# A change to a kernel

A Trainium2 kernel in Tile for eight cores. Each change is traced through the code before it is run; then its result is given, and at the end why.

## The inputs

From the reference program:

~~~python
D_MODEL = 1024
BATCH = 1
SEQ = 512
DEPTH = 1
CHUNK = 64
PLE_DIM = 256
HEAD_DIM = 64
SWA_HEADS = 8
SWA_KV_HEADS = 2
SWA_GROUP = SWA_HEADS // SWA_KV_HEADS
WINDOW = 128
SWA_BLOCK = WINDOW
FOX_HEADS = 8
FOX_BLOCK = 128
D_FF = 4 * D_MODEL
N_BRANCH = 2
RMS_EPS = 1e-6
SWA_Q = SWA_HEADS * HEAD_DIM
SWA_KV = SWA_KV_HEADS * HEAD_DIM
FOX_W = FOX_HEADS * HEAD_DIM
GATE_W = N_BRANCH * D_MODEL
SPLIT_POINTS = tuple(np.cumsum([SWA_Q, SWA_KV, SWA_KV, FOX_W, FOX_W, FOX_W, FOX_HEADS]).tolist())
D_IN = SPLIT_POINTS[-1] + GATE_W
kernel_name = "hybrid_swa_sink_fox_gated_block"
_drawn_inputs = setup_float32
def setup_float32(seed: int = 0) -> dict:
    key = jax.random.key(0)
    ks = jax.random.split(key, 18)
    def dense(k, fan_in, fan_out):
        return jax.random.normal(k, (DEPTH, fan_in, fan_out), jnp.float32) * fan_in ** -0.5
    def gain(k, shape):
        return 1.0 + 0.02 * jax.random.normal(k, shape, jnp.float32)
    return {
        "x": jax.random.normal(ks[0], (BATCH, SEQ, D_MODEL), jnp.float32),
        "p": jax.random.normal(ks[1], (DEPTH, BATCH, SEQ, PLE_DIM), jnp.float32),
        "g_mix": gain(ks[2], (DEPTH, D_MODEL)),
        "w_in": dense(ks[3], D_MODEL, D_IN),
        "b_forget": 3.0 + 0.5 * jax.random.normal(ks[4], (DEPTH, FOX_HEADS), jnp.float32),
        "swa_sinks": 0.5 * jax.random.normal(ks[5], (DEPTH, SWA_HEADS), jnp.float32),
        "w_br_swa": dense(ks[6], SWA_Q, D_MODEL),
        "w_br_fox": dense(ks[7], FOX_W, D_MODEL),
        "w_mix_out": dense(ks[8], D_MODEL, D_MODEL),
        "g_mlp": gain(ks[9], (DEPTH, D_MODEL)),
        "w_ff1": dense(ks[10], D_MODEL, D_FF),
        "w_ff2": dense(ks[11], D_FF, D_MODEL),
        "g_ple": gain(ks[12], (DEPTH, D_MODEL)),
        "w_ple_gate": dense(ks[13], D_MODEL, D_MODEL),
        "w_ple_proj": dense(ks[14], PLE_DIM, D_MODEL),
        "g_final": gain(ks[15], (D_MODEL,)),
    }
def setup_float32(seed=0):
    import zlib
    import numpy as np
    out = dict(_drawn_inputs(seed))
    spreads = {}
    factors = {'g_mix': 7.913,
     'swa_sinks': 8.0,
     'g_mlp': 9.432,
     'g_ple': 200.0,
     'g_final': 23.847,
     'p': 8.0,
     'w_ple_gate': 8.0,
     'w_ple_proj': 8.0}
    for name, (base, spread) in spreads.items():
        noise = np.random.default_rng([zlib.crc32(name.encode()), seed]).standard_normal(out[name].shape)
        drawn = base * np.exp(spread * noise) if base else spread * noise
        out[name] = __import__('jax').numpy.asarray(drawn.astype(out[name].dtype))
    for name, factor in factors.items():
        out[name] = (out[name] * factor).astype(out[name].dtype)
    return out
def setup_inputs():
    return {k: jnp.asarray(v).astype(jnp.bfloat16) for k, v in setup_float32(0).items()}
~~~

## The kernel

This version passes the check below.

~~~python
import concourse.bass as bass
from concourse import mybir
from concourse.libnrt import PhysicalAddress, get_dma_mask_from_physical, logical_to_physical_core_id
from concourse.masks import make_identity
BF = mybir.dt.bfloat16
F16 = mybir.dt.float16
F32 = mybir.dt.float32
AF = mybir.ActivationFunctionType
ALU = mybir.AluOpType
AX = mybir.AxisListType
ET = mybir.EngineType
ALL8 = ("core_a", "core_b", "hbm")
GROUPS = [list(range(8))]
EPS = 1e-6
NEG = -1e30
LNEXP = "natural_log_exp_and_others"
SIGM = "sigmoid_and_others"
def input_shard_spec():
    return {
        "p": (None, None, ALL8, None),
        "x": (None, ALL8, None),
        "b_forget": (None, ALL8),
        "swa_sinks": (None, ALL8),
        "w_ff1": (None, None, ALL8),
        "w_ff2": (None, ALL8, None),
    }
def kernel(tc, ins, outs):
    nc = tc.nc
    with (
        tc.sbuf_pool(name="sb", bufs=1) as sb,
        tc.sbuf_pool(name="wk", bufs=3) as wk,
        tc.psum_pool(name="ps", bufs=1) as pp,
        tc.manual_schedule(engines={ET.PE, ET.Activation, ET.DVE, ET.SP}),
    ):
        body(tc, nc, ins, outs[0], sb, wk, pp)
def body(tc, nc, ins, out, sb, wk, pp):
    V, S, G, T, D = nc.vector, nc.scalar, nc.gpsimd, nc.tensor, nc.sync
    def psA(name, dt=F32, shape=(128, 512)):
        return pp.tile(list(shape), dt, name=name, tag="A", bufs=4)
    def psB(name, dt=F32, shape=(128, 512)):
        return pp.tile(list(shape), dt, name=name, tag="B", bufs=2)
    def psC(name, dt=F32, shape=(128, 512)):
        return pp.tile(list(shape), dt, name=name, tag="C", bufs=2)
    def after(later, earlier):
        tc.add_manual_dep(later.ins, earlier.ins.name,
                          mybir.DependencyInfo(mybir.DependencyClass.Sync, mybir.DependencyReason.DATA),
                          reason="order of loads")
        return later
    S.preload_act_table_set(LNEXP)
    xo = sb.tile([64, 1024], BF, name="xo")
    S.dma_start(out=xo[:], in_=ins["x"][0])
    graw = sb.tile([8, 4, 128], BF, name="graw")
    gnames = ("g_mix", "g_mlp", "g_ple", "g_final")
    def load_g(i):
        src = ins[gnames[i]][:] if i == 3 else ins[gnames[i]][0]
        return (S if i == 0 else D).dma_start(out=graw[:, i, :], in_=src.rearrange("(k p) -> k p", p=128))
    load_g(0)
    bfo = sb.tile([128, 1], BF, name="bfo")
    S.dma_start(out=bfo[:], in_=ins["b_forget"][:, :].to_broadcast([128, 1]))
    w_in = ins["w_in"][0].rearrange("(k p) n -> p k n", p=128)
    wf8 = sb.tile([128, 8, 8], BF, name="wf8")
    S.dma_start(out=wf8[:], in_=w_in[:, :, 2304:2312])
    wbr = sb.tile([128, 8, 1024], BF, name="wbr", tag="big16")
    def load_br(h):
        D.dma_start(out=wbr[0:64, h:h + 2, :], in_=ins["w_br_swa"][0, h * 64:(h + 2) * 64].rearrange("(h d) n -> d h n", d=64))
        D.dma_start(out=wbr[64:128, h:h + 2, :], in_=ins["w_br_fox"][0, h * 64:(h + 2) * 64].rearrange("(h d) n -> d h n", d=64))
    pid = D.partition_id()
    QA, QB, KA, KB = (sb.tile([128, 512], F16, name=nm) for nm in ("QA", "QB", "KA", "KB"))
    sph = sb.tile([128, 4, 128], F16, name="sph")
    vz = sb.tile([128, 4, 3, 64], F16, name="vz")
    sinkc = sb.tile([128, 1], BF, name="sinkc")
    G.memset(sinkc[:], 0.0)
    wq = sb.tile([128, 8, 128], BF, name="wq")
    wkk = sb.tile([128, 8, 128], BF, name="wkk")
    wv = sb.tile([128, 8, 128], BF, name="wv")
    wf = sb.tile([128, 8, 1], BF, name="wf")
    wg = sb.tile([128, 8, 256], BF, name="wg")
    kv = (pid // 4) * 64
    D.dma_start(out=wq[:, :, 0:64], in_=w_in[:, :, bass.ds(pid * 64, 64)])
    D.dma_start(out=wq[:, :, 64:128], in_=w_in[:, :, bass.ds(pid * 64 + 768, 64)])
    D.dma_start(out=wkk[:, :, 0:64], in_=w_in[:, :, bass.ds(kv + 512, 64)])
    D.dma_start(out=wkk[:, :, 64:128], in_=w_in[:, :, bass.ds(pid * 64 + 1280, 64)])
    zero = sb.tile([128, 512], BF, name="zero")
    V.memset(zero[:], 0.0)
    slopes = sb.tile([128, 8], F32, name="slopes")
    for h in range(8):
        V.memset(slopes[:, h:h + 1], 2.0 ** (-(h + 1)))
    pid_s = S.partition_id()
    myslope = sb.tile([128, 1], F32, name="myslope")
    S.copy(myslope[:], slopes[:, bass.ds(pid_s, 1)])
    onesb = sb.tile([128, 128], BF, name="onesb")
    V.memset(onesb[:], 1.0)
    eps = sb.tile([128, 1], F32, name="eps")
    V.memset(eps[:], EPS)
    ramp = sb.tile([128, 32], BF, name="ramp")
    V.tensor_tensor_scan(ramp[:], onesb[:, 0:32], zero[:, 0:32], 0.0, op0=ALU.add, op1=ALU.add)
    rampT = sb.tile([128, 32], BF, name="rampT")
    V.transpose(rampT[:], ramp[:])
    idb = sb.tile([128, 128], BF, name="idb")
    V.memset(idb[:], 0.0)
    for i in range(4):
        r = slice(32 * i, 32 * i + 32)
        V.tensor_tensor(idb[r, r], ramp[r, :], rampT[r, :], op=ALU.is_equal)
    def warm(n, w=512):
        t = psB("warm")
        for _ in range(n):
            T.matmul(t[:, 0:w], zero[:, 0:128], zero[:, 0:w], start=True, stop=True)
    warm(4)
    xops = [psA("xops", BF, (128, 4, 64)) for _ in range(2)]
    for k in range(8):
        T.transpose(xops[k // 4][:, k % 4, :], xo[:, k * 128:(k + 1) * 128], idb[0:64, 0:64])
    gps = psC("gps", BF, (128, 4, 8))
    gT = sb.tile([128, 32], F32, name="gT")
    T.transpose(gps[:, 0, :], graw[:, 0, :], idb[0:8, 0:8])
    V.tensor_copy(gT[:, 0:8], gps[:, 0, :])
    def gB(i, k0, k1, w=64):
        return gT[:, 8 * i + k0:8 * i + k1].unsqueeze(2).to_broadcast([128, k1 - k0, w])
    def rstd_tail(sp, nm):
        ln = sb.tile([128, 64], F32, name="ln" + nm)
        S.activation(ln[:], sp[:], AF.Ln, bias=eps[:], scale=1.0 / 1024)
        r = sb.tile([128, 64], F32, name="r" + nm)
        S.activation(r[:], ln[:], AF.Exp, scale=-0.5)
        return r
    def stat_mm(sp, sq, k0, k1):
        for k in range(k0, k1):
            T.matmul(sp[:], onesb[:], sq[:, k, :], start=k == 0, stop=k == 7)
    H = ((0, 4), (4, 8))
    PIECES = ((0, 1), (1, 3), (3, 8))
    def norm_mul(nm, hg, r):
        u = []
        for i, (a, b) in enumerate(PIECES):
            t = sb.tile([128, b - a, 64], F16, name=f"{nm}{i}")
            last = V.tensor_tensor(t[:], hg[:, a:b, :], r[:].unsqueeze(1).to_broadcast([128, b - a, 64]), op=ALU.mult)
            u.append(t)
        return u, last
    def gather_u(u, nm, tag):
        res = []
        for i, (a, b) in enumerate(PIECES):
            t = sb.tile([128, b - a, 8, 64], F16, name=f"{nm}{i}", tag=f"{tag}{i}")
            with tc.collective(replica_groups=GROUPS, shared_outs=[t[:]], sems=1, stream=f"{nm}{i}") as cc:
                (recv,) = cc.sems
                inc = cc.remote_dma_broadcast_einops(t[:], u[i][:], remote_sem=recv, repeat="R p k f -> S p k R f")
                cc.wait_inc(recv, inc, acquire=[t[:]])
            res += [t[:, k] for k in range(b - a)]
        return res
    sq1 = sb.tile([128, 8, 64], BF, name="sq1")
    xg = sb.tile([128, 8, 64], F32, name="xg")
    ssp1 = psC("ssp1", F32, (128, 64))
    for i, (a, b) in enumerate(H):
        S.activation(sq1[:, a:b], xops[i][:], AF.Square)
        V.tensor_tensor(xg[:, a:b], xops[i][:], gB(0, a, b), op=ALU.mult)
        if i == 0:
            warm(1, 128)
        stat_mm(ssp1, sq1, a, b)
    r1 = rstd_tail(ssp1, "1")
    S.copy(wf[:], wf8[:, :, bass.ds(pid_s, 1)])
    u1, last_u1 = norm_mul("u1", xg, r1)
    warm(5)
    ua = gather_u(u1, "ua", "ug")
    def load_w(t, ap, k0, k1, dep=None):
        r = ap.rearrange("(k p) n -> p k n", p=128)
        i = D.dma_start(out=t[:, k0:k1, :], in_=r[:, k0:k1, :])
        if dep is not None:
            after(i, dep)
    after(D.dma_start(out=wv[:, :, 0:64], in_=w_in[:, :, bass.ds(kv + 640, 64)]), last_u1)
    D.dma_start(out=wv[:, :, 64:128], in_=w_in[:, :, bass.ds(pid * 64 + 1792, 64)])
    D.dma_start(out=sinkc[0:1, :], in_=ins["swa_sinks"][:, :])
    for i in range(2):
        D.dma_start(out=wg[:, i * 4:i * 4 + 4, :], in_=w_in[:, i * 4:i * 4 + 4, bass.ds(pid * 256 + 2312, 256)])
    for i in range(1, 4):
        load_g(i)
    po = sb.tile([64, 256], BF, name="po")
    D.dma_start(out=po[:], in_=ins["p"][0, 0])
    for h in range(0, 8, 2):
        load_br(h)
    wmix = sb.tile([128, 8, 1024], BF, name="wmix")
    for k in range(0, 6):
        load_w(wmix, ins["w_mix_out"][0], k, k + 1)
    tri = sb.tile([128, 512], F16, name="tri")
    G.memset(tri[:], 1.0)
    G.affine_select(out=tri[:], in_=tri[:], compare_op=ALU.is_ge, fill=0.0, base=0,
                    pattern=[[1, 512]], channel_multiplier=-1)
    cmask = sb.tile([128, 128], BF, name="cmask")
    G.memset(cmask[:], 0.0)
    G.affine_select(out=cmask[:], in_=cmask[:], compare_op=ALU.is_ge, fill=NEG, base=0,
                    pattern=[[-1, 128]], channel_multiplier=1)
    dist = sb.tile([128, 256], F32, name="dist")
    G.iota(dist[:], [[-1, 256]], base=128, channel_multiplier=1, allow_small_or_imprecise_dtypes=True)
    idh = sb.tile([128, 128], F16, name="idh")
    V.tensor_copy(idh[:], idb[:])
    dmask = sb.tile([128, 256], BF, name="dmask")
    V.scalar_tensor_tensor(dmask[:], dist[:], -1.0, dist[:], op0=ALU.mult, op1=ALU.min)
    V.memset(dmask[0:64, 192:256], NEG)
    V.memset(dmask[64:128, 0:64], NEG)
    dslope = sb.tile([128, 128], BF, name="dslope")
    V.tensor_scalar(dslope[:], idb[:], myslope[:], None, op0=ALU.mult)
    losel = sb.tile([64, 1], F32, name="losel")
    V.memset(losel[:], 0.0)
    V.memset(losel[0:2, :], -1.0)
    V.memset(losel[0:1, :], 0.0)
    V.memset(sph[:], 0.0)
    G.memset(QB[0:64, :], 0.0)
    G.memset(QB[0:3, :], 1.0)
    G.memset(QA[64:128, :], 0.0)
    G.memset(KA[64:128, :], 0.0)
    G.memset(vz[:, :, 1, :], 0.0)
    LAND = ((1, 2), (2, 4), (4, 6), (6, 8))
    land = [sb.tile([64, b - a, 1024], BF, name=f"land{a}") for a, b in LAND]
    for t in land:
        G.memset(t[:], 0.0)
    qp = psA("qp")
    kp = psA("kp")
    def qk_mm(w, p, k0, k1):
        for k in range(k0, k1):
            T.matmul(p[:], w[:, k, :], ua[k], start=k == 0, stop=k == 7)
    def f_mm():
        for t in range(4):
            for k in range(8):
                T.matmul(fps[:, t:t + 1], ua[k][:, 2 * t:2 * t + 2, :], wf[:, k, :], start=k == 0, stop=k == 7)
    vps = []
    def v_mm(i):
        p = psB("vps", F32, (128, 2, 128))
        for t in range(2):
            for k in range(8):
                T.matmul(p[:, t, :], ua[k][:, 4 * i + 2 * t:4 * i + 2 * t + 2, :], wv[:, k, :], start=k == 0, stop=k == 7)
        vps.append(p)
    def evac_half(eng, t, p, r, sc=1.0):
        r = slice(64 * r, 64 * r + 64)
        if eng is S:
            S.activation(t[r, :], p[r, :], AF.Copy, scale=sc)
        else:
            V.tensor_scalar(t[r, :], p[r, :], sc, None, op0=ALU.mult)
    fps = psC("fps", F32, (128, 4))
    lf, na, sp = (sb.tile([128, 4], F32, name=nm) for nm in ("lf", "na", "sp"))
    def sp_in():
        V.tensor_scalar(lf[:], fps[:], bfo[:], None, op0=ALU.add)
        V.scalar_tensor_tensor(na[:], lf[:], -1.0, lf[:], op0=ALU.mult, op1=ALU.min)
    def sp_act():
        S.activation(na[:], na[:], AF.Exp)
        S.activation(na[:], na[:], AF.Ln, bias=1.0)
    def sp_hi():
        V.scalar_tensor_tensor(sp[:], lf[:], 0.0, na[:], op0=ALU.min, op1=ALU.subtract)
        V.tensor_scalar(sph[:, :, 0:2], sp[:].unsqueeze(2).to_broadcast([128, 4, 2]), -1.0, None, op0=ALU.mult)
        V.scalar_tensor_tensor(sph[:, :, 2], sp[:], -1.0, sph[:, :, 0], op0=ALU.mult, op1=ALU.subtract)
    def v_out(eng, i):
        (S.copy if eng is S else V.tensor_copy)(vz[:, 2 * i:2 * i + 2, 0:3:2, :],
                                                vps[i][:].rearrange("p t (h d) -> p t h d", h=2))
    cps = psC("cps")
    chi = sb.tile([64, 512], F16, name="chi")
    def dec_mm():
        for t in range(4):
            T.matmul(cps[:, t * 128:512], sph[:, t, :], tri[:, 0:512 - t * 128], start=t == 0, stop=t == 3)
    def c_hi():
        S.copy(chi[:], cps[0:64, :])
    def c_lo():
        V.scalar_tensor_tensor(KB[0:64, :], chi[:], losel[:], cps[0:64, :], op0=ALU.mult, op1=ALU.add)
    oT = psC("oT")
    oS = sb.tile([128, 512], F16, name="oS")
    gsend = sb.tile([128, 2, 512], F16, name="gsend")
    class Unit:
        def __init__(self, half, n):
            self.half, self.n = half, n
            self.kb0 = (n - 1 if n else 0) if half == 0 else 0
            self.nk = n + 1 - self.kb0
            self.w = self.nk * 128
        def scores(self):
            qs = slice(self.n * 128, (self.n + 1) * 128)
            ks = slice(self.kb0 * 128, (self.n + 1) * 128)
            w = self.w
            s = self.s = psA("s")
            if self.half == 0:
                T.matmul(s[:, 0:w], QA[:, qs], KA[:, ks], start=True, stop=False)
                T.matmul(s[:, 0:w], dslope[:], dmask[:, 256 - w:256], start=False, stop=True)
                T.matmul(s[:, w:w + 1], onesb[:], sinkc[:], start=True, stop=True)
                self.we = w + 1
            else:
                T.matmul(s[:, 0:w], QB[:, qs], KB[:, ks], start=True, stop=False)
                T.matmul(s[:, w - 128:w], idb[:], cmask[:], start=False, stop=True)
                self.we = w
        def rmax(self):
            self.nm = wk.tile([128, 1], F32, name="nm", bufs=6)
            V.tensor_reduce(self.nm[:], self.s[:, 0:self.we], axis=AX.X, op=ALU.max, negate=True)
        def exp(self):
            self.P = wk.tile([128, 513], F16, name="P", bufs=6)
            self.rs = wk.tile([128, 1], F32, name="rs", bufs=6)
            S.activation(self.P[:, 0:self.we], self.s[:, 0:self.we], AF.Exp, bias=self.nm[:], accum_out=self.rs[:])
        def diag(self):
            rc = wk.tile([128, 1], F32, name="rc", bufs=6)
            V.reciprocal(rc[:], self.rs[:])
            self.dr = wk.tile([128, 128], F16, name="dr", bufs=6)
            V.tensor_scalar(self.dr[:], idh[:], rc[:], None, op0=ALU.mult)
        def trans(self):
            self.pt = psB("pt")
            for j in range(self.nk):
                T.matmul(self.pt[:, j * 128:(j + 1) * 128], self.P[:, j * 128:(j + 1) * 128], self.dr[:], start=True, stop=True)
        def evac(self, eng):
            self.PT = wk.tile([128, 512], F16, name="PT", bufs=8)
            (S.copy if eng is S else V.tensor_copy)(self.PT[:, 0:self.w], self.pt[:, 0:self.w])
        def pv(self):
            h, n = self.half, self.n
            for j in range(self.nk):
                T.matmul(oT[:, n * 128:(n + 1) * 128], vz[:, self.kb0 + j, h:h + 2, :],
                         self.PT[:, j * 128:(j + 1) * 128], start=False, stop=False, skip_group_check=True)
    gall = sb.tile([128, 2, 8, 64], F16, name="gall")
    def gate_act(b, gp):
        r = S.activation(gsend[:, b, :], gp[:], AF.Sigmoid)
        dst = gall[:, b]
        with tc.collective(replica_groups=GROUPS, shared_outs=[dst], sems=1, stream=f"g{b}") as cc:
            (recv,) = cc.sems
            inc = cc.remote_dma_broadcast_einops(dst, gsend[:, b, :], remote_sem=recv, rearrange="R p (S f) -> S p R f")
            cc.wait_inc(recv, inc, acquire=[dst])
        return r
    A = [Unit(0, n) for n in range(4)]
    B = [Unit(1, n) for n in range(4)]
    T.matmul(oT[:], zero[:, 0:128], zero[:], start=True, stop=False, skip_group_check=True)
    gp = [psC("gp0"), None]
    def gate_part(b, k0, k1):
        if gp[b] is None:
            gp[b] = psA("gp1")
        for k in range(k0, k1):
            T.matmul(gp[b][:], wg[:, k, b * 128:(b + 1) * 128], ua[k], start=k == 0, stop=k == 7)
    qk_mm(wkk, kp, 0, 1)
    qk_mm(wq, qp, 0, 1)
    qk_mm(wq, qp, 1, 3)
    qk_mm(wkk, kp, 1, 3)
    f_mm()
    qk_mm(wkk, kp, 3, 8)
    sp_in()
    sp_act()
    sp_hi()
    qk_mm(wq, qp, 3, 8)
    evac_half(S, KB, kp, 1)
    evac_half(V, KA, kp, 0)
    dec_mm()
    evac_half(S, QA, qp, 0, 0.125)
    evac_half(V, QB, qp, 1, 0.125)
    v_mm(0)
    c_hi()
    c_lo()
    A[3].scores()
    v_out(S, 0)
    A[1].scores()
    A[3].rmax()
    B[2].scores()
    A[1].rmax()
    B[1].scores()
    A[3].exp()
    v_mm(1)
    B[2].rmax()
    A[1].exp()
    B[1].rmax()
    B[2].exp()
    A[3].diag()
    B[3].scores()
    A[1].diag()
    B[1].exp()
    A[2].scores()
    B[2].diag()
    A[1].trans()
    v_out(S, 1)
    gate_part(1, 0, 2)
    B[3].rmax()
    B[2].trans()
    A[1].evac(V)
    A[0].scores()
    B[3].exp()
    gate_part(1, 2, 4)
    B[1].diag()
    A[2].rmax()
    B[2].evac(S)
    B[1].trans()
    B[0].scores()
    B[3].diag()
    A[1].pv()
    A[2].exp()
    gate_part(0, 0, 2)
    B[0].rmax()
    B[1].evac(V)
    B[0].exp()
    B[3].trans()
    A[2].diag()
    A[3].trans()
    A[0].rmax()
    gate_part(0, 2, 4)
    B[3].evac(S)
    A[3].evac(V)
    B[2].pv()
    B[0].diag()
    A[0].exp()
    A[2].trans()
    A[3].pv()
    B[0].trans()
    A[0].diag()
    gate_part(0, 4, 6)
    A[2].evac(S)
    B[0].evac(S)
    A[0].trans()
    A[2].pv()
    B[0].pv()
    B[3].pv()
    A[0].evac(S)
    B[1].pv()
    V.tensor_copy(oS[:, 128:512], oT[:, 128:512])
    gate_part(0, 6, 8)
    A[0].pv()
    S.preload_act_table_set(SIGM)
    last_o = V.tensor_copy(oS[:, 0:128], oT[:, 0:128])
    oall = sb.tile([128, 8, 64], F16, name="oall")
    with tc.collective(replica_groups=GROUPS, shared_outs=[oall[:]], sems=1, stream="o") as cc:
        (recv,) = cc.sems
        inc = cc.remote_dma_broadcast_einops(oall[:], oS[:], remote_sem=recv, rearrange="R p (S f) -> S p R f")
        cc.wait_inc(recv, inc, acquire=[oall[:]])
    last_g = gate_act(0, gp[0])
    gate_part(1, 4, 8)
    last_g = gate_act(1, gp[1])
    S.preload_act_table_set(LNEXP)
    for k in range(6, 8):
        load_w(wmix, ins["w_mix_out"][0], k, k + 1, last_g if k == 6 else None)
    mp = []
    def mp_init(i):
        a, b = H[i]
        p = psB("mp", F32, (128, 4, 64))
        T.matmul(p[:], zero[:, 0:128], zero[:, 0:256], start=True, stop=False, skip_group_check=True)
        for m in range(a, b):
            T.matmul(p[:, m - a, :], xo[:, m * 128:(m + 1) * 128], idb[0:64, 0:64], start=False, stop=False, skip_group_check=True)
        mp.append(p)
    mp_init(0)
    t1 = sb.tile([128, 8, 64], F16, name="t1")
    t2 = sb.tile([128, 8, 64], F16, name="t2")
    mixed = sb.tile([128, 8, 64], F16, name="mixed")
    for a, b in H:
        ya = psA("ya", F32, (128, 4, 64))
        yb = psA("yb", F32, (128, 4, 64))
        for m in range(a, b):
            ms = slice(m * 128, (m + 1) * 128)
            for h in range(8):
                T.matmul(ya[:, m - a, :], wbr[0:64, h, ms], oall[0:64, h, :], start=h == 0, stop=h == 7)
                T.matmul(yb[:, m - a, :], wbr[64:128, h, ms], oall[64:128, h, :], start=h == 0, stop=h == 7)
        def by_core(t):
            return t.rearrange("p (r b) f -> p r b f", b=2)
        gv = gall[:].rearrange("p b r f -> p r b f")
        V.tensor_tensor(by_core(t1[:, a:b]), by_core(ya[:]), gv[:, a // 2:b // 2], op=ALU.mult)
        V.tensor_tensor(by_core(t2[:, a:b]), by_core(yb[:]), gv[:, 4 + a // 2:4 + b // 2], op=ALU.mult)
        V.tensor_tensor(mixed[:, a:b], t1[:, a:b], t2[:, a:b], op=ALU.add)
    def proj64(p, w, src, k0, k1, m0=0, m1=8):
        for m in range(m0, m1):
            for k in range(k0, k1):
                T.matmul(p[:, m - m0, :], w[:, k, m * 128:(m + 1) * 128], src[:, k, :], start=k == k0, stop=k == k1 - 1)
    w1 = sb.tile([128, 8, 512], BF, name="w1")
    for k in range(0, 8, 2):
        load_w(w1, ins["w_ff1"][0], k, k + 2, last_g if k == 0 else None)
    wproj = sb.tile([128, 2, 1024], BF, name="wproj")
    load_w(wproj, ins["w_ple_proj"][0], 0, 2)
    mp_init(1)
    gps = psC("gps2", BF, (128, 3, 8))
    for i in range(3):
        T.transpose(gps[:, i, :], graw[:, 1 + i, :], idb[0:8, 0:8])
    V.tensor_copy(gT[:, 8:32], gps[:])
    pops = psC("pops", BF, (128, 2, 64))
    for k in range(2):
        T.transpose(pops[:, k, :], po[:, k * 128:(k + 1) * 128], idb[0:64, 0:64])
    poT = sb.tile([128, 2, 64], BF, name="poT")
    V.tensor_copy(poT[:], pops[:])
    def mix_mm(i, k0, k1):
        a, b = H[i]
        for m in range(a, b):
            for k in range(k0, k1):
                T.matmul(mp[i][:, m - a, :], wmix[:, k, m * 128:(m + 1) * 128], mixed[:, k, :], start=False, stop=False,
                         skip_group_check=True)
    h1 = sb.tile([128, 8, 64], F32, name="h1")
    hg1 = sb.tile([128, 8, 64], F32, name="hg1")
    sq2 = sb.tile([128, 8, 64], BF, name="sq2")
    ssp2 = psC("ssp2", F32, (128, 64))
    mix_mm(0, 0, 4)
    mix_mm(1, 0, 4)
    mix_mm(0, 4, 8)
    mix_mm(1, 4, 8)
    for i, (a, b) in enumerate(H):
        S.activation(sq2[:, a:b], mp[i][:], AF.Square)
        V.tensor_tensor(hg1[:, a:b], mp[i][:], gB(1, a, b), op=ALU.mult)
        stat_mm(ssp2, sq2, a, b)
    r2 = rstd_tail(ssp2, "2")
    u2, last_u2 = norm_mul("u2", hg1, r2)
    for i, (a, b) in enumerate(H):
        S.copy(h1[:, a:b], mp[i][:])
    ub = gather_u(u2, "ub", "ug")
    w2 = sb.tile([128, 4, 1024], BF, name="w2")
    for k in range(4):
        load_w(w2, ins["w_ff2"][0], k, k + 1, last_u2 if k == 0 else None)
    wple = sb.tile([128, 8, 1024], BF, name="wple", tag="big16")
    for k in range(8):
        load_w(wple, ins["w_ple_gate"][0], k, k + 1)
    pjp = psC("pjp", F32, (128, 8, 64))
    for m in range(8):
        for k in range(2):
            T.matmul(pjp[:, m, :], wproj[:, k, m * 128:(m + 1) * 128], poT[:, k, :], start=k == 0, stop=k == 1)
    pj = sb.tile([128, 8, 64], F32, name="pj")
    S.copy(pj[:], pjp[:])
    warm(2)
    aT = sb.tile([128, 4, 512], F16, name="aT")
    fp = [psA("fp") for _ in range(4)]
    for k0, k1 in ((0, 2), (2, 4)):
        for m in range(4):
            for k in range(k0, k1):
                T.matmul(fp[m][:], w1[:, k, m * 128:(m + 1) * 128], ub[k], start=k == 0, stop=False)
    for m in range(4):
        for k in range(4, 8):
            T.matmul(fp[m][:], w1[:, k, m * 128:(m + 1) * 128], ub[k], start=False, stop=k == 7)
        rl = wk.tile([128, 512], F16, name="rl")
        S.activation(rl[:], fp[m][:], AF.Relu, scale=1.0 / 16)
        V.tensor_tensor(aT[:, m, :], rl[:], rl[:], op=ALU.mult)
    CH = [(0, 2), (2, 4), (4, 6), (6, 7), (7, 8)]
    recvs = []
    h2 = sb.tile([128, 8, 64], F32, name="h2")
    hg2 = sb.tile([128, 8, 64], F32, name="hg2")
    sq3 = sb.tile([128, 8, 64], BF, name="sq3")
    ssp3 = psC("ssp3", F32, (128, 64))
    def ff2_mm(dp, m, k0, k1, t0=0, t1=512):
        for k in range(k0, k1):
            T.matmul(dp[:], w2[:, k, m * 128:(m + 1) * 128], aT[:, k, t0:t1], start=k == 0, stop=k == 3)
    def ff2_chunk(c):
        a, b = CH[c]
        n = b - a
        ds_ = wk.tile([128, n, 512], F16, name=f"ds{n}", bufs=3 if n == 2 else 2)
        if c == 4:
            for i, (f, t0) in enumerate(((V.tensor_copy, 0), (S.copy, 256))):
                dp = psA("dp", F32, (128, 256))
                ff2_mm(dp, a, 0, 4, t0, t0 + 256)
                f(ds_[:, 0, t0:t0 + 256], dp[:])
        elif c == 0:
            dps = [psA("dp") for _ in range(2)]
            for k0, k1 in ((0, 3), (3, 4)):
                for m in range(2):
                    ff2_mm(dps[m], m, k0, k1)
            V.tensor_copy(ds_[:, 0, :], dps[0][:])
            S.copy(ds_[:, 1, :], dps[1][:])
        else:
            for m in range(a, b):
                dp = psA("dp")
                ff2_mm(dp, m, 0, 4)
                if m % 2 or m == 6:
                    S.copy(ds_[:, m - a, :], dp[:])
                else:
                    V.tensor_copy(ds_[:, m - a, :], dp[:])
        dr_ = wk.tile([128, 8, n, 64], F16, name=f"drr{n}", bufs=3 if n == 2 else 2)
        with tc.collective(replica_groups=GROUPS, shared_outs=[dr_[:]], sems=1, stream=f"d{c}") as cc:
            (recv,) = cc.sems
            inc = cc.remote_dma_broadcast_einops(dr_[:], ds_[:], remote_sem=recv, rearrange="R p m (S f) -> S p R m f")
            cc.wait_inc(recv, inc, acquire=[dr_[:]])
        recvs.append(dr_)
    def sum_chunk(c):
        a, b = CH[c]
        sp2 = psB("sp2", F32, (128, b - a, 64))
        for r in range(8):
            T.matmul(sp2[:], idh[:], recvs[c][:, r, :, :], start=r == 0, stop=r == 7)
        V.scalar_tensor_tensor(h2[:, a:b, :], sp2[:], 256.0, h1[:, a:b, :], op0=ALU.mult, op1=ALU.add)
        S.activation(sq3[:, a:b], h2[:, a:b], AF.Square)
    for c in range(5):
        ff2_chunk(c)
    for c in range(4):
        sum_chunk(c)
    V.tensor_tensor(hg2[:, 0:4], h2[:, 0:4], gB(2, 0, 4), op=ALU.mult)
    sum_chunk(4)
    V.tensor_tensor(hg2[:, 4:8], h2[:, 4:8], gB(2, 4, 8), op=ALU.mult)
    stat_mm(ssp3, sq3, 0, 7)
    warm(1)
    stat_mm(ssp3, sq3, 7, 8)
    warm(4)
    r3 = rstd_tail(ssp3, "3")
    S.preload_act_table_set(SIGM)
    u3 = sb.tile([128, 8, 64], F16, name="u3")
    for a, b in H:
        V.tensor_tensor(u3[:, a:b], hg2[:, a:b], r3[:].unsqueeze(1).to_broadcast([128, 4, 64]), op=ALU.mult)
    th3 = sb.tile([128, 8, 64], F32, name="th3")
    ad = sb.tile([128, 8, 64], F32, name="ad")
    h3 = sb.tile([128, 8, 64], F32, name="h3")
    hg3 = sb.tile([128, 8, 64], BF, name="hg3")
    sq4 = sb.tile([128, 8, 64], BF, name="sq4")
    ssp4 = psC("ssp4", F32, (64, 1))
    PARTS = ((0, 3), (3, 6), (6, 8))
    lps = []
    for a, b in PARTS:
        lp = psA("lp", F32, (128, b - a, 64))
        proj64(lp, wple, u3, 0, 8, a, b)
        lps.append(lp)
    ops = [psB("op", BF, (64, 512)) for _ in range(2)]
    for i, (a, b) in enumerate(PARTS):
        S.activation(th3[:, a:b], lps[i][:], AF.Sigmoid)
        if i == 1:
            S.activation(sq4[:, 0:3], h3[:, 0:3], AF.Square)
        V.tensor_tensor(ad[:, a:b], th3[:, a:b], pj[:, a:b], op=ALU.mult)
        V.tensor_tensor(h3[:, a:b], ad[:, a:b], h2[:, a:b], op=ALU.add)
        if i == 1:
            G.tensor_tensor(sq4[:, a:b], h3[:, a:b], h3[:, a:b], op=ALU.mult)
        if i == 2:
            S.preload_act_table_set(LNEXP)
            V.tensor_tensor(sq4[:, a:b], h3[:, a:b], h3[:, a:b], op=ALU.mult)
        (V if i == 2 else G).tensor_tensor(hg3[:, a:b], h3[:, a:b], gB(3, a, b), op=ALU.mult)
    for k in range(8):
        T.matmul(ssp4[:], sq4[:, k, :], onesb[:, 0:1], start=k == 0, stop=k == 7)
        if k == 2:
            warm(1)
    for k in range(8):
        T.transpose(ops[k // 4][:, k % 4 * 128:k % 4 * 128 + 128], hg3[:, k, :], idb[:])
    r4 = sb.tile([64, 1], F32, name="r4")
    ln4 = sb.tile([64, 1], F32, name="ln4")
    S.activation(ln4[:], ssp4[:], AF.Ln, bias=eps[0:64], scale=1.0 / 1024)
    S.activation(r4[:], ln4[:], AF.Exp, scale=-0.5)
    ob = sb.tile([64, 1024], BF, name="ob")
    S.activation(ob[:, 0:512], ops[0][:], AF.Copy, scale=r4[:])
    V.tensor_scalar(ob[:, 512:1024], ops[1][:], r4[:], None, op0=ALU.mult)
    D.dma_start(out=out[0, 0:64], in_=ob[:])
    with tc.collective(replica_groups=GROUPS, shared_outs=[t[:] for t in land], sems=4, stream="z") as cc:
        for arm in tc.SwitchCoreId([ET.Pool], n=256):
            rank = arm.logical % 8
            def phys(r):
                return logical_to_physical_core_id(arm.logical - rank + r, arm.node_id_4)
            to = PhysicalAddress.from_phys(phys(0), node_id=arm.node_id_4)
            for i, (a, b) in enumerate(LAND):
                if a <= rank < b:
                    cc.remote_dma(land[i][:, rank - a, :], ob[:], remote_sem=cc.sems[i], pid=to.pnc, routing_id=to.rid,
                                  dma_engine_mask=get_dma_mask_from_physical(arm.pa.phys, to.phys))
            if rank == 0:
                cc.wait_entry_barrier(synchronizes=[t[:] for t in land])
                for i, (a, b) in enumerate(LAND):
                    n = sum(get_dma_mask_from_physical(phys(r), to.phys).bit_count() for r in range(a, b))
                    cc.wait_inc(cc.sems[i], n, acquire=[land[i][:]])
    for i, (a, b) in enumerate(LAND):
        (S if i % 2 else D).dma_start(out=out[0, a * 64:b * 64].rearrange("(r p) f -> p r f", p=64), in_=land[i][:])
~~~

## The check

Each version is built for the chip and then run in the instruction-level simulator with its race detector on. The run must end, and the outputs must be finite and agree with the reference within bounds. A version can fail by a data race, a semaphore race, a deadlock, NaN or inf, wrong values, a read of memory that it has not written, or a refusal by the build. The simulator fills memory that was never written with NaN and refuses most reads of bytes that still belong to an earlier tile. Tile gives a tile its slot at its first write; tiles of one tag take their slots in the order in which the code first writes them, while other ready work may be reordered; a deadlock over slots is found when the kernel is built.

## Change 1, to the kernel above

~~~diff
--- before.py
+++ after.py
@@ -49,6 +49,9 @@
     S.preload_act_table_set(LNEXP)
     xo = sb.tile([64, 1024], BF, name="xo")
     S.dma_start(out=xo[:], in_=ins["x"][0])
+    w_in = ins["w_in"][0].rearrange("(k p) n -> p k n", p=128)
+    wf8 = sb.tile([128, 8, 8], BF, name="wf8")
+    S.dma_start(out=wf8[:], in_=w_in[:, :, 2304:2312])
     graw = sb.tile([8, 4, 128], BF, name="graw")
     gnames = ("g_mix", "g_mlp", "g_ple", "g_final")
     def load_g(i):
@@ -57,9 +60,6 @@
     load_g(0)
     bfo = sb.tile([128, 1], BF, name="bfo")
     S.dma_start(out=bfo[:], in_=ins["b_forget"][:, :].to_broadcast([128, 1]))
-    w_in = ins["w_in"][0].rearrange("(k p) n -> p k n", p=128)
-    wf8 = sb.tile([128, 8, 8], BF, name="wf8")
-    S.dma_start(out=wf8[:], in_=w_in[:, :, 2304:2312])
     wbr = sb.tile([128, 8, 1024], BF, name="wbr", tag="big16")
     def load_br(h):
         D.dma_start(out=wbr[0:64, h:h + 2, :], in_=ins["w_br_swa"][0, h * 64:(h + 2) * 64].rearrange("(h d) n -> d h n", d=64))
@@ -101,8 +101,8 @@
     for i in range(4):
         r = slice(32 * i, 32 * i + 32)
         V.tensor_tensor(idb[r, r], ramp[r, :], rampT[r, :], op=ALU.is_equal)
-    def warm(n, w=512):
-        t = psB("warm")
+    def warm(n, w=512, ps=None):
+        t = (ps or psB)("warm")
         for _ in range(n):
             T.matmul(t[:, 0:w], zero[:, 0:128], zero[:, 0:w], start=True, stop=True)
     warm(4)
@@ -449,8 +449,6 @@
     w1 = sb.tile([128, 8, 512], BF, name="w1")
     for k in range(0, 8, 2):
         load_w(w1, ins["w_ff1"][0], k, k + 2, last_g if k == 0 else None)
-    wproj = sb.tile([128, 2, 1024], BF, name="wproj")
-    load_w(wproj, ins["w_ple_proj"][0], 0, 2)
     mp_init(1)
     gps = psC("gps2", BF, (128, 3, 8))
     for i in range(3):
@@ -479,6 +477,7 @@
         S.activation(sq2[:, a:b], mp[i][:], AF.Square)
         V.tensor_tensor(hg1[:, a:b], mp[i][:], gB(1, a, b), op=ALU.mult)
         stat_mm(ssp2, sq2, a, b)
+        warm(10 if i else 1, ps=psA)
     r2 = rstd_tail(ssp2, "2")
     u2, last_u2 = norm_mul("u2", hg1, r2)
     for i, (a, b) in enumerate(H):
@@ -487,31 +486,26 @@
     w2 = sb.tile([128, 4, 1024], BF, name="w2")
     for k in range(4):
         load_w(w2, ins["w_ff2"][0], k, k + 1, last_u2 if k == 0 else None)
+    wproj = sb.tile([128, 2, 1024], BF, name="wproj")
+    load_w(wproj, ins["w_ple_proj"][0], 0, 2)
     wple = sb.tile([128, 8, 1024], BF, name="wple", tag="big16")
     for k in range(8):
         load_w(wple, ins["w_ple_gate"][0], k, k + 1)
-    pjp = psC("pjp", F32, (128, 8, 64))
-    for m in range(8):
-        for k in range(2):
-            T.matmul(pjp[:, m, :], wproj[:, k, m * 128:(m + 1) * 128], poT[:, k, :], start=k == 0, stop=k == 1)
-    pj = sb.tile([128, 8, 64], F32, name="pj")
-    S.copy(pj[:], pjp[:])
-    warm(2)
     aT = sb.tile([128, 4, 512], F16, name="aT")
     fp = [psA("fp") for _ in range(4)]
-    for k0, k1 in ((0, 2), (2, 4)):
+    for k0, k1 in PIECES[:-1]:
         for m in range(4):
             for k in range(k0, k1):
                 T.matmul(fp[m][:], w1[:, k, m * 128:(m + 1) * 128], ub[k], start=k == 0, stop=False)
     for m in range(4):
-        for k in range(4, 8):
+        for k in range(PIECES[-1][0], 8):
             T.matmul(fp[m][:], w1[:, k, m * 128:(m + 1) * 128], ub[k], start=False, stop=k == 7)
         rl = wk.tile([128, 512], F16, name="rl")
         S.activation(rl[:], fp[m][:], AF.Relu, scale=1.0 / 16)
         V.tensor_tensor(aT[:, m, :], rl[:], rl[:], op=ALU.mult)
     CH = [(0, 2), (2, 4), (4, 6), (6, 7), (7, 8)]
     recvs = []
-    h2 = sb.tile([128, 8, 64], F32, name="h2")
+    h2 = sb.tile([128, 8, 64], F16, name="h2")
     hg2 = sb.tile([128, 8, 64], F32, name="hg2")
     sq3 = sb.tile([128, 8, 64], BF, name="sq3")
     ssp3 = psC("ssp3", F32, (128, 64))
@@ -548,6 +542,19 @@
             inc = cc.remote_dma_broadcast_einops(dr_[:], ds_[:], remote_sem=recv, rearrange="R p m (S f) -> S p R m f")
             cc.wait_inc(recv, inc, acquire=[dr_[:]])
         recvs.append(dr_)
+    def sum_chunk_dve(c):
+        a, b = CH[c]
+        src = recvs[c]
+        n = 8
+        while n > 2:
+            n //= 2
+            t = wk.tile([128, n, b - a, 64], F16, name=f"tree{n}", bufs=1)
+            V.tensor_tensor(t[:], src[:, 0:n], src[:, n:2 * n], op=ALU.add)
+            src = t
+        s1 = wk.tile([128, b - a, 64], F32, name="tree1", bufs=1)
+        V.tensor_tensor(s1[:], src[:, 0], src[:, 1], op=ALU.add)
+        V.scalar_tensor_tensor(h2[:, a:b, :], s1[:], 256.0, h1[:, a:b, :], op0=ALU.mult, op1=ALU.add)
+        S.activation(sq3[:, a:b], h2[:, a:b], AF.Square)
     def sum_chunk(c):
         a, b = CH[c]
         sp2 = psB("sp2", F32, (128, b - a, 64))
@@ -557,7 +564,9 @@
         S.activation(sq3[:, a:b], h2[:, a:b], AF.Square)
     for c in range(5):
         ff2_chunk(c)
-    for c in range(4):
+        if c == 2:
+            sum_chunk_dve(0)
+    for c in range(1, 4):
         sum_chunk(c)
     V.tensor_tensor(hg2[:, 0:4], h2[:, 0:4], gB(2, 0, 4), op=ALU.mult)
     sum_chunk(4)
@@ -565,15 +574,21 @@
     stat_mm(ssp3, sq3, 0, 7)
     warm(1)
     stat_mm(ssp3, sq3, 7, 8)
-    warm(4)
+    pjp = psC("pjp", F32, (128, 8, 64))
+    for m in range(8):
+        for k in range(2):
+            T.matmul(pjp[:, m, :], wproj[:, k, m * 128:(m + 1) * 128], poT[:, k, :], start=k == 0, stop=k == 1)
+    pj = sb.tile([128, 8, 64], F16, name="pj")
+    warm(2)
     r3 = rstd_tail(ssp3, "3")
     S.preload_act_table_set(SIGM)
+    S.copy(pj[:], pjp[:])
     u3 = sb.tile([128, 8, 64], F16, name="u3")
     for a, b in H:
         V.tensor_tensor(u3[:, a:b], hg2[:, a:b], r3[:].unsqueeze(1).to_broadcast([128, 4, 64]), op=ALU.mult)
-    th3 = sb.tile([128, 8, 64], F32, name="th3")
-    ad = sb.tile([128, 8, 64], F32, name="ad")
-    h3 = sb.tile([128, 8, 64], F32, name="h3")
+    th3 = sb.tile([128, 8, 64], F16, name="th3")
+    ad = sb.tile([128, 8, 64], F16, name="ad")
+    h3 = sb.tile([128, 8, 64], F16, name="h3")
     hg3 = sb.tile([128, 8, 64], BF, name="hg3")
     sq4 = sb.tile([128, 8, 64], BF, name="sq4")
     ssp4 = psC("ssp4", F32, (64, 1))
~~~

### Trace

1. The hunks, in order.
- `w_in` and the `wf8` load move ahead of `graw`, `load_g(0)` and `bfo` on the ACT queue.
- `warm` gains `ps=None`, so its tile may carry tag A.
- The `wproj` tile and load move from after `w1` to after `w2` on the SP queue.
- `warm(10 if i else 1, ps=psA)` follows each `stat_mm(ssp2, ...)`.
- The `pjp` matmuls, the `pj` copy and a `warm(2)` leave the spot before `fp`. They return around `r3`, where `warm(4)` goes. `pj` becomes F16.
- The `fp` loop splits at `PIECES` (1, 3, 8) instead of 2, 4, 8.
- `h2`, `th3`, `ad`, `h3` become F16.
- `sum_chunk_dve(0)`, a tree of adds on VectorE, runs after `ff2_chunk(2)`. `sum_chunk` then covers 1 to 3, and 4 as before.

2. The ACT loads: is a name used before it exists? `w_in` needs only `ins`. `wf8` is written by its own DMA, and its first reader is `S.copy(wf[:], wf8[:, :, bass.ds(pid_s, 1)])`, much later. The later `wq` loads still find `w_in` defined. Nothing else reads across the swap.

3. The psA warm tiles: can they starve tag A (4 bufs)? First writes on TensorE go `ya0, yb0, ya1, yb1`, then warm, warm, then four `fp`. The first warm needs `ya0`'s slot back. `ya0` is read by the `t1` product, which precedes `mixed`, which `mix_mm` has already consumed on the same in-order PE stream. The second warm takes `yb0`'s slot on the same grounds. Neither warm tile has a reader, so each frees after its own matmul, and the four `fp` find four slots. The warm columns are 0:512 of F32, 2048 bytes, one bank. That bank differs from those of `ssp2` and `mp`, so its `start=True` clears no bits of an open group. Operand `zero` was memset near the top.

4. The `fp` loop: does every k run exactly once? `PIECES[:-1]` gives k=0 and then k=1,2 for m=0..3; the last loop runs k=3..7. Eight terms, start only at 0, stop only at 7. `ub` has 1+2+5 = 8 entries. The pieces now line up with the gather's tiles.

5. `wproj` and `pjp`: is `wproj` loaded before use, and can the SP queue block? SP runs the `w2` loads (the first waits for `last_u2`), then `wproj`, then `wple`. `wple` waits for `wbr` readers that finished in the `ya`/`yb` phase. Nothing leading to `last_u2` needs `wproj`. The matmuls read `wproj` under Tile's dependency.

Tag C has 2 bufs. Late first writes go `gps2, pops, ssp2, ssp3, pjp, ssp4`. At `ssp3`, `gps2` and `pops` have been copied and `ssp2` feeds `r2`, which precedes `u2`, the gather and all of FF2. `ssp3` and `pjp` hold two slots together. `ssp4` needs one returned: `ssp3` is read by the Ln of `r3`, and `pjp` by `S.copy(pj[:], pjp[:])`, both ahead of the Sigmoids on ACT. Neither needs `ssp4`. No cycle.

`pjp` is 8*64*4 = 2048 bytes, one bank. Its m groups run one after another on disjoint columns, so a later `start` clears only bits that a finished group no longer needs.

The copy follows the load of the sigmoid set; the Trainium skill's page "ScalarE: Activation LUTs" says copy is filler present in every set.

6. `sum_chunk_dve(0)` by hand. `recvs[0]` is [128, 8, 2, 64].
- Trip 1: n=4, `tree4` [128,4,2,64] = src 0:4 + 4:8.
- Trip 2: n=2, `tree2` = 0:2 + 2:4. The loop ends, as 2 > 2 is false.
- `s1` = 0 + 1 in F32, shape [128,2,64].

All eight ranks enter once. The last op multiplies by 256 and adds `h1[:, 0:2]`, written earlier on ACT by `S.copy(h1[:, a:b], mp[i][:])`. Inputs are in SBUF and start at partition 0, so the two-input quadrant hazard does not arise. Each tree tag is written once, so `bufs=1` never recycles.

7. Can the new wait on VectorE close a cycle? VectorE order is now: copies of chunks 0–2, tree (waits for receive of d0), copies of chunks 3, 4. Receive d0 needs every core's `ds_` for chunk 0, copied before the tree on every core, plus the send. Could Pool wait for d0 only after sending d3, which needs chunk 3's copy behind the tree? The code puts `wait_inc` of d0 inside chunk 0's collective, before d3's. A scheduler honouring dependencies also cannot issue d3's send before the VectorE copy it depends on. No cycle there.

ACT's new `Square` on `sq3[:, 0:2]` waits for `h2`, then runs chunk 3's copy. TensorE's `dp` tiles of chunks 3 and 4 wait only for `dp` evacuations; those of chunks 1 and 2 stand before the tree on both engines. `ds2` and `drr2` have 3 bufs for exactly three chunks.

8. Tag B after the changes: `mp` x2, then `sp2` for chunks 1..4, warms, `ops`. `mp` is freed by ACT's `h1` copies, issued before FF2's relus. Each `sp2` is freed by its `scalar_tensor_tensor`. Fewer tiles than before, same order.

9. Is the first read of `recvs[0]` ordered after remote data? `cc.wait_inc(recv, inc, acquire=[dr_[:]])` acquires the tile, and the VectorE add is a reader of it. `tree4` is local. The full count is unchanged, one semaphore per stream `d{c}`.

10. Range of F16. `u2` is about 9.4 in spread, so FF1 outputs about 9.4; relu squared through `w_ff2` gives a spread near sqrt(1.5)*89, about 109. `h2` peaks in the high hundreds, below 65504. Tree values are divided by 256, well below 10. `pj` has a spread 8*8 = 64; `h3` is of order 130. `hg2` (times 200) stays F32, and `hg3` and the squares are BF. No overflow.

11. Precision: the gate logits have a spread near 200*8 = 1600, so Sigmoid is almost a step. Does F16 `h2` flip gates? Its rounding is about 2^-12 relative, the size already present in `u3`, in `ds_` and in the gathered activations. It adds a few tenths to a logit of 1600, touching a fraction near 1e-4 of entries, no new order of error. `h3` in F16 is finer than the BF `hg3`. The F16 tree adds two roundings for chunks m=0,1 only.

12. Operands: VectorE and GpSimd now mix F16 `h3` with F32 `gT`; VectorE computes in fp32 and already mixed F16 with F32 in `t1`. GpSimd's ordinary elementwise path computes in fp32 per the Trainium skill's GPSIMD page, and its operands are all SBUF. SBUF falls: five tiles lose 1024 bytes each, the trees add 1024+512+512.

13. Weighing. No step found a fault. The riskiest new access is VectorE's read of `recvs[0]` mid-FF2, closed by `wait_inc(... acquire=[dr_[:]])` and by chunk 0's copies preceding it on every core. The residual doubt is added rounding before a steep Sigmoid. The forecast is that this version passes.

Verdict before the run: it passes the check (chance of passing: 88 in 100).

### Result

The version passed the check.

## Why change 1 passed

A near version deadlocked:

~~~text
concourse.bass_interp.DeadlockException: Deadlock detected!
Tile warm_851 (needed by I-852, InstMatmult from kernel.py::107) is waiting for a slot of tag 'B' of pool 'ps' (bufs=2); all of that tag's slots are held by mp_609, mp_761.
If the tiles on a line above must be live at the same time, raise bufs= for their tag or give some of them another tag.
Core 0, ins I-855, InstMatmult from kernel.py::126 deadlocked waiting for instruction I-852, InstMatmult from kernel.py::107 to start in instruction I-855
Core 0, ins I-856, InstMatmult from kernel.py::126 deadlocked waiting for instruction I-855, InstMatmult from kernel.py::126 to start in instruction I-856
[cut]
~~~

From that version to this one:

~~~diff
--- before.py
+++ after.py
@@ -102,6 +102,6 @@
         r = slice(32 * i, 32 * i + 32)
         V.tensor_tensor(idb[r, r], ramp[r, :], rampT[r, :], op=ALU.is_equal)
-    def warm(n, w=512):
-        t = psB("warm")
+    def warm(n, w=512, ps=None):
+        t = (ps or psB)("warm")
         for _ in range(n):
             T.matmul(t[:, 0:w], zero[:, 0:128], zero[:, 0:w], start=True, stop=True)
@@ -478,5 +478,5 @@
         V.tensor_tensor(hg1[:, a:b], mp[i][:], gB(1, a, b), op=ALU.mult)
         stat_mm(ssp2, sq2, a, b)
-        warm(10 if i else 1)
+        warm(10 if i else 1, ps=psA)
     r2 = rstd_tail(ssp2, "2")
     u2, last_u2 = norm_mul("u2", hg1, r2)
~~~

The place most easily broken is `warm(10 if i else 1, ps=psA)`, which sits after `stat_mm(ssp2, sq2, a, b)` while both `mp` tiles are alive. `mp` comes from `psB`, tag B, `bufs=2`, so the two `mp` tiles fill that tag. They are released only after their last readers, `S.copy(h1[:, a:b], mp[i][:])`, which come after `r2` and `norm_mul`.

In the near version the same call had no `ps=psA`, so its tile took tag B. The message says so: `warm_851` waits for a slot of tag 'B', all "held by mp_609, mp_761". The next waiters, I-855 and I-856, come from `kernel.py::126`, which is the `stat_mm` matmul by line count. The code closes the cycle: the warm matmul holds TensorE's in-order stream, the second `stat_mm` stands behind it, `r2` needs `ssp2` complete, and in ACT's program order the `h1` copies that would free `mp` come after `r2`'s Ln and Exp.

With `ps=psA` the tile draws on tag A (`bufs=4`). There the `ya` and `yb` tiles have been read by the `t1` and `t2` products, on which `mixed` and the earlier `mix_mm` depend. So the slots come free without anything behind the warm matmul. The deciding rule, slots per tag, comes from the code and the message.

On a chip. No chip run of this version is shown, and a pass in the simulator leaves that open.

The trace in hindsight. Step 3 decided it: it asked about the psA warm tiles and found slots returned by `ya` and `yb`. It did not say that tag B would have been full of `mp` there; step 8 tells when `mp` is freed.

Step 8's "Fewer tiles than before, same order" holds. Tag B loses the `warm(2)` tile before `fp`, the `sp2` of chunk 0, and `warm(4)`, and gains the `warm(2)` after `pjp`, so the count is lower, and the tiles that remain keep their order, with chunk 1's `sp2` now the first. The relus that step 8 calls FF2's are FF1's: they read `fp`.

Step 7 argues from "A scheduler honouring dependencies"; the settled fact is that `cc.wait_inc` executes nothing by default and holds no engine, while later reads and writes of `dr_` wait. Step 7 is also false in giving VectorE a copy of chunk 3: that chunk is m = 6 alone, which `if m % 2 or m == 6` sends to `S.copy`, so d3's send waits for an ACT copy, which stands behind the tree through the `Square` on `sq3[:, 0:2]`. Its conclusion of no cycle still holds. The pass settles the precision doubt of step 11 for these inputs in the simulator.

To carry over. When a scratch matmul is added to a manually scheduled stream, check whether every slot of its PSUM tag is held there by tiles whose last readers wait on work behind it.
